# A change to a kernel

A Trainium2 kernel in raw Bass. Each change is traced through the code before it is run; then its result is given, and at the end why.

## The inputs

From the reference program:

~~~python
D_MODEL = 1024
BATCH = 1
SEQ = 256
DEPTH = 2
HEAD_DIM = 64
N_HEAD_SLOTS = D_MODEL // HEAD_DIM
MIX_WIDTH = N_HEAD_SLOTS * HEAD_DIM
HEADS_PER_MIXER = N_HEAD_SLOTS // 2
KV_HEADS = 2
GROUP = HEADS_PER_MIXER // KV_HEADS
HQ = HEADS_PER_MIXER * HEAD_DIM
KVW = KV_HEADS * HEAD_DIM
Q_BLOCK = 128
NSA_CMP_LEN = 32
NSA_CMP_STRIDE = 16
NSA_SEL_LEN = 64
NSA_SEL_TOP = 8
NSA_WINDOW = 512
NSA_FORCE = 1e4
SWA_WINDOW = 128
MOBA_BLOCK = 256
MOBA_TOP = 3
MOBA_Q_CHUNK = 32
REL_BUCKETS = 32
REL_MAX_DIST = 128
D_FF = ((8 * D_MODEL // 3 + 255) // 256) * 256
RMS_EPS = 1e-6
NEG = -1e30
AB_WIDTH = HQ + 6 * KVW + 3 * HEADS_PER_MIXER + HQ + 2 * KVW
CD_WIDTH = HQ + 2 * KVW + 3 * HQ
N_EVEN = (DEPTH + 1) // 2
N_ODD = DEPTH // 2
DEPTH_2 = 1
MIX_WIDTH_2 = D_MODEL
D_CONV = MIX_WIDTH_2 // 2
D_SSM = MIX_WIDTH_2 - D_CONV
CONV_HEAD_DIM = 64
CONV_HEADS = D_CONV // CONV_HEAD_DIM
CONV_WIDTH = 3
SSM_GROUP_CH = 16
SSM_GROUPS = D_SSM // SSM_GROUP_CH
SSM_STATE = 64
N_MOD = 9
def setup_inputs(seed=0):
    out = dict(first_inputs(seed))
    for name, value in second_inputs(seed + 1).items():
        if name != "x":
            out[name + "_2"] = value
    return out
def setup_inputs(seed=0):
    import zlib
    import numpy as np
    out = dict(_drawn_inputs(seed))
    spreads = {}
    factors = {'swa_sinks': 8.0,
     'b_mod_2': 3.171,
     'ffn1_norm_2': 8.0,
     'mix_norm_2': 3.829,
     'lambda_re_2': 64.0,
     'lambda_im_2': 29.6,
     'log_dt_2': 40.12,
     'ssm_b_re_2': 42.832,
     'ssm_b_im_2': 39.384,
     'ssm_c_re_2': 44.232,
     'ssm_c_im_2': 34.904,
     'glu_b_2': 56.613,
     'out_norm_conv_2': 35.513,
     'out_norm_ssm_2': 32.341,
     'ffn2_norm_2': 8.0}
    for name, (base, spread) in spreads.items():
        noise = np.random.default_rng([zlib.crc32(name.encode()), seed]).standard_normal(out[name].shape)
        drawn = base * np.exp(spread * noise) if base else spread * noise
        out[name] = __import__('jax').numpy.asarray(drawn.astype(out[name].dtype))
    for name, factor in factors.items():
        out[name] = (out[name] * factor).astype(out[name].dtype)
    return out
~~~

## The kernel

This version passes the check below. Parts that the changes do not touch are left out, as marked.

~~~python
import math
from contextlib import ExitStack
import numpy as np
import concourse.bass as bass
from concourse import mybir
NEG = -1e30
RAW, HL, AHEAD = 5, 6, 4
COLS, HALF = 2048, 1024
WORK0, NWORK = 4, 4
LNEXP = "natural_log_exp_and_others"
def small_items():
    return [("mb", 168), ("nw", 64), ("f1n", 8), ("mxn", 8), ("f2n", 8), ("fin", 8),
# ... lines 13 to 59 left out
    def up(self, *events, by=1):
        self.n += by
        for ev in events:
            self.value[ev] = self.n
        return self.sem, by
    def at(self, event):
        return self.sem, self.value.get(event, 1) if Tally.counting else self.value[event]
    def now(self):
        return self.sem, self.n
# ... lines 69 to 74 left out
    def wait_ge(self, sem, v):
        if v > self.met.get(id(sem), 0):
            self.met[id(sem)] = v
            self.e.wait_ge(sem, v)
class Banks:
# ... lines 80 to 83 left out
        self.idle, self.bank, self.before, self.holder = list(range(self.n)), {}, {}, {}
    def take(self, key):
        i = self.idle.pop(0)
        self.bank[key], self.before[key], self.holder[i] = i, self.holder.get(i), key
        return i
    def give(self, key):
        self.idle.append(self.bank[key])
class Walk:
    def __init__(self, plan, units, where, order):
        self.plan, self.units, self.where, self.order = plan, units, where, order
        self.at_unit = {u: n for n, u in enumerate(units)}
        self.place = sorted(self.at_unit[u] for u in order)
# ... lines 96 to 100 left out
    def catch_up(self, n, ahead=0):
        a = self.unit
        while self.unit < min(n + 1 + ahead, len(self.units)):
            j, h = self.units[self.unit]
            s = self.order.get((j, h))
            if j >= self.load or (s is not None and s >= HL and s - HL not in self.hl):
                assert self.unit > n
                break
            if h == 1:
                self.freed.add(j)
# ... lines 111 to 122 stand in the diff
            self.freed.add(j)
# ... lines 124 to 135 left out
def build(nc, xT, small, vecs, ssm, consts, firsts, WS, scratch, gates_out, out):
# ... lines 137 to 139 left out
    O = mybir.AluOpType
    F = mybir.ActivationFunctionType
# ... lines 142 to 148 left out
    order = {u: n for n, u in enumerate(u for u in units if plan[u[0]][0] == "w")}
    ctx = ExitStack()
    with ctx:
        def sb(name, shape, dt=fp32):
            return ctx.enter_context(nc.sbuf_tensor(name, shape, dt))
        def tally(name):
            return Tally(nc, ctx, name)
        PS = ctx.enter_context(nc.psum_tensor("PS", [128, 8, 512], fp32))
# ... lines 157 to 161 left out
        X = sb("X", [128, 2, 1024])
        TMP = sb("TMP", [128, 8, 256])
        SQ = sb("SQ", [128, 8, 256])
        HH = sb("HH", [128, 8, 256], f32r)
        HLo = sb("HLo", [128, 8, 256], f32r)
        nones = sb("nones", [128, 128])
# ... lines 168 to 170 left out
        MV = sb("MV", [128, 168])
        AV = sb("AV", [128, 8])
# ... lines 173 to 175 left out
        RS = sb("RS", [128, 4, 256])
        HDH = sb("HDH", [128, 3, 256], f32r)
        HDL = sb("HDL", [128, 3, 256], f32r)
        FB = sb("FB", [128, 1024])
        SC = sb("SC", [128, 13312])
        eps = sb("eps", [128, 2])
        NR = sb("NR", [128, 16])
        kint = sb("kint", [128, 16], i32)
        P, A, D, G = tally("pe_done"), tally("act_done"), tally("dve_done"), tally("pool_done")
        IN = [tally(f"chunk{i}") for i in range(RAW)]
        SMALL, XIN, FIRST, CONST = tally("small_in"), tally("x_in"), tally("first_in"), tally("const_in")
        CIN, C2IN, FIN = tally("c_in"), tally("cond_in"), tally("final_in")
        ROWOUT, ROWIN = tally("row_out"), tally("row_in")
# ... lines 189 to 191 left out
        banks = Banks(NWORK)
        HF, SIL = [FB[:, o:o + 512].rearrange("p (a n) -> p a n", a=2) for o in (0, 512)]
        def S(n):
            o, w = so[n]
            return SM[:, o:o + w]
        def C(n):
            o, w = co[n]
            return CN[:, o:o + w]
        def FI(n):
            return SC[:, 10752 + fo[n][0]:10752 + fo[n][0] + fo[n][1]]
        def bank(key):
            return PS[:, WORK0 + banks.bank[key], :]
        def acc_tile(n):
            return PS[:, n // 2, (n % 2) * 256:(n % 2) * 256 + 256]
        def acc_rows(qt):
            return PS[:, 2 * qt:2 * qt + 2, :].rearrange("p b n -> p (b n)")
        def turned(k):
            return PS[:, k % 4, k // 4 * 256:k // 4 * 256 + 256]
        def grow(tag):
            if tag in ("f0", "f1", "f3"):
                return FB[:, :]
            return SC[:, 7168:8192] if tag == "f2" else sqf[:, 0:1024]
        def junk(tag, qt):
            return sqf[:, 1024:2048] if qt == 0 else sqf[:, 0:1024] if tag in ("ab", "f0", "f1", "f3") else FB[:, :]
# ... lines 216 to 234 left out
        DUP = SC[:, 11904:12928].rearrange("p (s g n) -> p s g n", s=2, g=2)
# ... lines 236 to 244 left out
        wgh, wgl = [x[:, 0, 0:192].rearrange("p (k n) -> p k n", k=8) for x in (HDH, HDL)]
        gy = [flat(TMP[:, 4 * qt:4 * qt + 4, :]) for qt in range(2)]
# ... lines 247 to 252 stand in the diff
        def s_slot(tag, i):
# ... lines 254 to 304 left out
        def pe(e):
            w = Waits(e)
# ... lines 307 to 313 stand in the diff
                return D.at(("free", key)) if ("free", key) in D.value else A.at(("free", key))
            def take(key):
                i = banks.take(key)
                last = banks.before[key]
                if last is not None and last[0] != "idle":
                    w.wait_ge(*freed(last))
                return PS[:, WORK0 + i, :]
            def busy_wide(n):
                idle[0] += 1
                key = ("idle", idle[0])
                ps = take(key)
                for i in range(n):
                    mm(ps[:, :], HH[:, 0, 0:128], flat(HH[:, 0:2, :]), True, True)
                banks.give(key)
# ... lines 328 to 337 left out
            def weight(key, half):
                walk.weight(key, half)
                w.wait_ge(*D.at(("lo", order[where[key], half])))
                return split(key, half)
            def used(key, half):
# ... lines 343 to 351 stand in the diff
                w.wait_ge(*D.at(("hlo", tag, k)))
                return mm(o, wt[0], src[1], False, stop)
            def linear_fm(key, src, tag, kt, nt, prs=None):
                for pr in prs or range(nt // 2):
                    ps = take((key, pr))
                    for h in range(2):
                        half, t = (2 * pr + h) * 2 // nt, (2 * pr + h) % (nt // 2)
# ... lines 359 to 390 left out
            def rows(name, acts, k, wt, first, last, done, qts=(0, 1)):
                for qt in qts:
                    a = [x[:, k, qt * 128:qt * 128 + 128] for x in acts]
                    for h in range(2):
                        o, c = PS[:, 2 * qt + h, :], slice(h * 512, h * 512 + 512)
                        mm(o, a[0], wt[0][:, c], first, False)
                        mm(o, a[0], wt[1][:, c], False, False)
                        i = mm(o, a[1], wt[0][:, c], False, last)
                        if last and qt + h < 2:
                            i.then_inc(*P.up(("acc", name, 2 * qt + h)))
                if done:
                    i.then_inc(*P.up(("acc", name, 3), *done))
            def linear_out(name, ks):
                for k in ks:
                    key = (name, k // 2)
                    wt = weight(key, k % 2)
                    w.wait_ge(*A.at(("hh", name, k)))
                    w.wait_ge(*D.at(("hlo", name, k)))
                    rows(name, (HH, HLo), k, wt, k == 0, k == 7, [used(key, k % 2)])
            def total(ps, k, tag, first, last):
                w.wait_ge(*D.at(("total", tag, k)))
# ... lines 412 to 430 stand in the diff
                    wt = weight(key, j % 2)
                    w.wait_ge(*D.at(("hdl", tag, j)))
                    rows(tag, (HDH, HDL), j % 3, wt, j == 0, j == 21, [("down", tag, j), used(key, j % 2)])
                for j in range(22):
# ... lines 435 to 442 left out
                    for g, k in turns:
# ... lines 444 to 447 left out
                        if k == 7:
                            i.then_inc(*P.up(("in", tag, j), used(key, g)))
# ... lines 450 to 452 left out
                        mods(gcol + 8)
# ... lines 454 to 461 stand in the diff
                w.wait_ge(*A.at(("fm", tag)))
# ... lines 463 to 501 left out
            def out_half(name, ks, qt):
                for k in ks:
# ... lines 504 to 510 stand in the diff
            w.wait_ge(*FIRST.at("in"))
# ... lines 512 to 624 left out
            out_half("abo", (4, 5), 0)
# ... lines 626 to 635 stand in the diff
                values_only(("cd", 6 + i))
            keys_values(("cd", 8))
# ... lines 638 to 670 left out
            for i in range(6):
# ... lines 672 to 677 left out
                if i > 2:
                    values("cd", CD, i - 3)
            out_half("cdo", (0, 1, 2, 3, 4, 5), 0)
# ... lines 681 to 687 stand in the diff
                    ps = take(("turn", n, c))
# ... lines 689 to 694 left out
            def lags(j):
                if j == 11:
                    ps = take("kk")
                    w.wait_ge(*D.at(("cl", 2)))
                    for i in range(16):
                        o = ps[32 * (i % 4):32 * (i % 4) + 32, i // 4 * 96:i // 4 * 96 + 96]
                        for c in range(2):
                            x = mm(o, BB[0][:, c, i, :], CL[:, c, i, 0:3, :], i < 4 and c == 0, c == 1)
# ... lines 703 to 711 stand in the diff
                ps = [drive_bank(b).rearrange("p (u c t) -> p u c t", u=4, c=2) for b in range(4)]
                w.wait_ge(*A.at("u"))
                for u in range(4):
                    for c in range(2):
                        for n in range(4):
                            for b in range(4):
                                rows = slice(32 * b, 32 * b + 32)
# ... lines 719 to 762 left out
            linear_out("o2", range(4))
            ps = take(("xs", "ssmy"))
# ... lines 765 to 772 stand in the diff
            walk = Walk(plan, units, where, order)
            def fn(o, a, f, **k):
                return e.activation(o, a, f, **k)
            def high(us):
                for j, h in us:
                    if plan[j][0] == "w":
                        s = order[j, h]
                        w.wait_ge(*loaded(j))
# ... lines 781 to 788 stand in the diff
                w.wait_ge(*P.at(("sum", tag)))
# ... lines 790 to 815 stand in the diff
                parts(tag, 2 * i, PS[:, i, :].rearrange("p (a b) -> p a b", a=2))
            def evacuate(key, dst, ev, scale=1.0):
                w.wait_ge(*P.at(("lin", key, 0)))
                fn(dst, bank((key, 0)), F.Copy, scale=scale).then_inc(*A.up(("free", (key, 0)), ev))
# ... lines 820 to 827 left out
            def values_only(key, dst, ev):
# ... lines 829 to 831 left out
                fn(VT[:, :, dst:dst + 256], bank((key, 0)).rearrange("p (q n) -> p q n", q=2), F.Copy) \
                    .then_inc(*A.up(("free", (key, 0)), ev))
            def squares(tag, src, ready, n=8, SQ=SQ):
# ... lines 835 to 853 stand in the diff
                    key = (tag, "in", j)
                    high(walk.weight(key, 0))
# ... lines 856 to 868 left out
                    fn(SIL[:, j % 2, :], bank((key, 0))[:, 0:256], F.Silu).then_inc(*A.up(("sil", tag, j)))
# ... lines 870 to 872 left out
                    if j > 2:
                        w.wait_ge(*P.at(("down", tag, j - 3)))
# ... lines 875 to 882 stand in the diff
                    w.wait_ge(*P.at(("v", tag, i - 4)))
                fn(p_slot(tag, i), bank(("t", tag, i)), F.Copy).then_inc(*A.up(("free", ("t", tag, i))))
# ... lines 885 to 894 left out
            e.dma_start(X[:, :, :], xT).then_inc(*XIN.up("in", by=16))
            e.dma_start(SC[:, 10752:10752 + fw], firsts).then_inc(*FIRST.up("in", by=16))
            e.dma_start(CN[:, :], consts).then_inc(*CONST.up("in", by=16))
# ... lines 898 to 900 left out
            for q in range(2):
# ... lines 902 to 908 stand in the diff
                    o = 4608 + (hh * 4 + c) * 512
                    w.wait_ge(*P.at(("flip", hh, c)))
                    fn(SC[:, o:o + 512], bank(("flip", hh, c)), F.Copy) \
                        .then_inc(*A.up(("free", ("flip", hh, c)), ("bias", hh, c)))
# ... lines 913 to 957 left out
                    exps("ab", i, *AB[i])
# ... lines 959 to 972 left out
            for i in (2, 3):
                w.wait_ge(*P.at(("v", "ab", 11 + 2 * i)))
# ... lines 975 to 981 stand in the diff
                    w.wait_ge(*D.at("angle"))
                    fn(s1, r_, F.Sin, scale=0.5).then_inc(*A.up("sin"))
                    fn(c1, r_, F.Abs).then_inc(*A.up("abs"))
# ... lines 985 to 991 stand in the diff
                use(("cd", i), 1)
                evacuate(("cd", i), flat(FMT[:, 2 * i:2 * i + 2, :]), ("proj", "cd", i), 0.125 if i < 2 else 1.0)
# ... lines 994 to 1014 left out
            for n in range(6):
# ... lines 1016 to 1020 left out
                        exps("cd", i, *CD[i])
                high(walk.spare(2))
                two_stages(n)
# ... lines 1024 to 1035 stand in the diff
                    n, c = (j - 5) // 4, (j - 5) % 4
                    w.wait_ge(*P.at(("turn", n, c)))
                    fn(BT[:, c, n].rearrange("p u s -> p (u s)"), bank(("turn", n, c)), F.Copy) \
                        .then_inc(*A.up(("free", ("turn", n, c)), "bt"))
            def lags(j):
                if j == 0:
                    w.wait_ge(*SSMIN.at("c"))
                    fn(CL[:, 0, :, 0, :], CRAW[:, 0], F.Copy).then_inc(*A.up())
                    fn(CL[:, 1, :, 0, :], CRAW[:, 1], F.Copy, scale=-1.0).then_inc(*A.up("c0"))
                if j == 12:
                    w.wait_ge(*P.at("kk"))
                    w.wait_ge(*G.at("kt0"))
                    for b in range(4):
                        rows = slice(32 * b, 32 * b + 32)
# ... lines 1050 to 1056 stand in the diff
            for n in range(2):
                use(("in2", n), 0)
                use(("in2", n), 1)
                w.wait_ge(*P.at(("lin", ("in2", n), 0)))
                fn(U4[:, 2 * n:2 * n + 2].rearrange("p t j m -> p t m j"),
                   bank((("in2", n), 0)).rearrange("p (t m j) -> p t m j", t=2, j=4), F.Copy) \
                    .then_inc(*A.up(("free", (("in2", n), 0)), "u" if n else "u0"))
# ... lines 1064 to 1085 left out
            for pr in range(2):
                use(("glu", 0), pr)
                w.wait_ge(*P.at(("lin", ("glu", 0), pr)))
                for h in range(2):
                    j = 2 * pr + h
                    fn(Y[:, j, :], bank((("glu", 0), pr))[:, h * 256:(h + 1) * 256], F.Sigmoid,
                       bias=S("glub")[:, j:j + 1]).then_inc(*A.up(("sig", j), ("free", (("glu", 0), pr))))
# ... lines 1093 to 1096 left out
            for j in range(4):
# ... lines 1098 to 1107 stand in the diff
            def gemv(j, m, t):
# ... lines 1109 to 1117 left out
            def low(us):
                for j, h in us:
                    if plan[j][0] == "mod":
                        gemv(j, plan[j][1], h)
                    elif plan[j][0] == "w":
                        s = order[j, h]
# ... lines 1124 to 1131 stand in the diff
            def root(tag, slot):
                r, q, ps = RS[:, slot, :], RS[:, 2, :], bank(("xs", tag))
                w.wait_ge(*A.at(("rexp", tag)))
                e.scalar_tensor_tensor(q, ps[:, 0:256], 1e-6, r, O.add, O.mult).then_inc(*D.up(("free", ("xs", tag))))
                w.wait_ge(*D.now())
                e.scalar_tensor_tensor(q, q, -0.5, r, O.mult, O.mult).then_inc(*D.up())
                w.wait_ge(*D.now())
# ... lines 1139 to 1172 stand in the diff
                rest(7)
            def gate(tag, gcol, f, g):
                w.wait_ge(*D.now())
                if g is None:
                    e.tensor_scalar(GV[:, :], MV[:, gcol:gcol + 8], f, None, O.mult).then_inc(*D.up(("gv", tag)))
                else:
                    e.tensor_tensor(GV[:, :], MV[:, gcol:gcol + 8], g, O.mult).then_inc(*D.up(("gv", tag)))
            def parts(tag, k, src, n=2):
                w.wait_ge(*A.at(("hh", tag, k)))
                e.tensor_tensor(HLo[:, k:k + n, :], src, HH[:, k:k + n, :].bitcast(fp32), O.subtract) \
                    .then_inc(*D.up(*[("hlo", tag, k + i) for i in range(n)]))
            def out_parts(tag, i):
                parts(tag, 2 * i, PS[:, i, :].rearrange("p (a b) -> p a b", a=2))
# ... lines 1186 to 1217 stand in the diff
                    low(walk.weight(key, 0))
# ... lines 1219 to 1230 left out
                    e.tensor_tensor(HF[:, j % 2, :], SIL[:, j % 2, :], bank((key, 0))[:, 256:512], O.mult) \
                        .then_inc(*D.up(("hf", tag, j), ("free", (key, 0))))
                    w.wait_ge(*A.at(("hdh", tag, j)))
                    e.tensor_tensor(HDL[:, j % 3, :], HF[:, j % 2, :], HDH[:, j % 3, :].bitcast(fp32), O.subtract) \
                        .then_inc(*D.up(("hdl", tag, j)))
                    if j == 12:
                        gate(after, *row)
                    if j > 1:
# ... lines 1239 to 1246 stand in the diff
                s3 = s_slot(tag, i).rearrange("p (h k) -> p h k", h=nh)
# ... lines 1248 to 1259 left out
            def biased(tag, i, q0, ktile, vcol, bh, b, gate, sink, last, qt, nh, h0):
# ... lines 1261 to 1269 left out
                for n in range(nh):
                    e.tensor_tensor_reduce(s3[:, n, :], bank(("s", tag, i))[:, n * kw:(n + 1) * kw],
                                           BI[:, bh + h0 + n, bo:bo + kw], 1.0,
                                           sk[:, n:n + 1] if sink else eps[:, 1:2], O.add, O.max, m[:, n:n + 1]) \
                        .then_inc(*D.up(("free", ("s", tag, i))))
                w.wait_ge(*D.now())
                if sink:
                    e.tensor_tensor(ex, sk, m, O.subtract).then_inc(*D.up())
                    w.wait_ge(*D.now())
# ... lines 1279 to 1285 stand in the diff
            for n in range(6):
                use(("ab", n), 0)
                use(("ab", n), 1)
            pe2 = S("pe").unsqueeze(2).unsqueeze(3).to_broadcast([128, 16, 2, 15])
            def cmp_windows(s):
                w.wait_ge(*DUPED.at("in"))
                for hp in range(2):
                    rows = slice(hp * 64, hp * 64 + 64)
                    src = DUP[rows, s, 0, :]
# ... lines 1295 to 1355 left out
            use(("abo", 0), 0)
            use(("abo", 0), 1)
# ... lines 1358 to 1365 stand in the diff
                    e.tensor_scalar(o, a, x, None, f).then_inc(*D.up(*ev))
# ... lines 1367 to 1390 left out
            def rates():
# ... lines 1392 to 1420 left out
                yield tt(d2, nr, S("lim"), O.mult)
                yield tt(qi, qi, d2, O.subtract)
# ... lines 1423 to 1430 stand in the diff
            def stick_scores(g):
# ... lines 1432 to 1444 left out
                    e.tensor_tensor(zm[:, i, :], zm[:, i, :], bank(("sc", g, i))[:, 0:384], O.add) \
# ... lines 1446 to 1453 left out
            for n in range(6):
# ... lines 1455 to 1460 left out
                low(walk.spare(2))
# ... lines 1462 to 1470 stand in the diff
                yield tt(t1, x, qrb, O.mult)
# ... lines 1472 to 1491 left out
            def outputs():
# ... lines 1493 to 1499 left out
                for u in range(4):
                    yield e.tensor_scalar(KT[:, u, 3, :], C("ident"), S("ssmd")[:, u:u + 1], None, O.mult) \
# ... lines 1502 to 1512 stand in the diff
                af, bf, vf = sqf[:, 0:512], sqf[:, 512:1024], sqf[:, 1024:1536]
# ... lines 1514 to 1542 left out
                e.tensor_tensor(z, x, bank((key, 0)), O.mult).then_inc(*D.up(("free", (key, 0))))
# ... lines 1544 to 1590 left out
            for j in range(4):
# ... lines 1592 to 1605 stand in the diff
            w = Waits(e)
# ... lines 1607 to 1706 left out
        for engine in (pe, act, dve, pool, sp):
# ... lines 1708 to 1754 left out
def kernel(**inputs):
# ... lines 1756 to 1772 left out
    ab = f["w_in_ab"][0]
    cd = f["w_in_cd"][0]
    abo, cdo = f["w_out_ab"][0], f["w_out_cd"][0]
    abo = np.concatenate([abo[pairs], abo[512 + pairs]])
    cdo = np.concatenate([cdo[pairs], cdo[512:]])
# ... lines 1778 to 1786 left out
    for j, (kind, key) in enumerate(plan):
# ... lines 1788 to 1791 left out
        elif key[0] in ("ab", "cd", "in2"):
            m, cs = {"ab": (ab, abc), "cd": (cd, cdc), "in2": (in2, i2c)}[key[0]]
            a = m[:, np.concatenate(cs)[key[1] * 256:key[1] * 256 + 256]]
            a = fm(a) if key in (("ab", 7), ("cd", 6), ("cd", 7)) else tiles(a)
        elif key[0] in ("abo", "cdo", "o2"):
# ... lines 1797 to 1854 left out
~~~

## The check

Each version is built for the chip and then run in the instruction-level simulator with its race detector on. The run must end, and the outputs must be finite and agree with the reference within bounds. A version can fail by a data race, a semaphore race, a deadlock, NaN or inf, wrong values, a read of memory that it has not written, or a refusal by the build. The simulator fills memory that was never written with NaN and refuses most reads of bytes that still belong to an earlier tile.

## Change 1, to the kernel above

~~~diff
--- before.py
+++ after.py
@@ -111,12 +111,12 @@
                 self.more()
             self.unit += 1
         return self.units[a:self.unit]
-    def weight(self, key, half):
+    def weight(self, key, half, ahead=AHEAD):
         j = self.where[key]
         n = self.at_unit[j, half]
         if self.plan[j][0] == "raw":
             return self.catch_up(n)
-        return self.catch_up(n, self.place[min(self.order[j, half] + AHEAD, len(self.place) - 1)] - n)
+        return self.catch_up(n, self.place[min(self.order[j, half] + ahead, len(self.place) - 1)] - n)
     def done(self, key, half):
         j = self.where[key]
         if self.plan[j][0] == "raw":
@@ -247,6 +247,8 @@
         dg = RS[:, 2, :].rearrange("p (q n) -> p q n", q=2)
         s_, v_, z_, q_, r_n = [NR[:, 2 * i:2 * i + 2] for i in range(5)]
         h_ = NR[:, 12:16]
+        cols = [slice(0, 1), slice(1, 2), slice(0, 2)]
+        first_key = {t: (t, "in", 0) if t[0] == "f" else (t, 0) for t in ("f0", "cd", "f1", "f2", "in2", "f3")}
         tab = S("tab")
         vbs = [SC[0:8, 11648 + 384 * q:12032 + 384 * q] for q in range(2)]
         H2 = [(HH[:, k, :], HLo[:, k, :]) for k in range(8)]
@@ -307,7 +309,6 @@
             walk = Walk(plan, units, where, order)
             idle = [0]
             opened = set()
-            unturned = {(tag, k) for tag in ("ab", "f0", "cd", "f1", "f2", "in2", "f3") for k in range(4, 8)}
             def mm(o, l, r, start, stop):
                 return e.matmul(o, l, r, start=start, stop=stop, skip_group_check=True)
             def freed(key):
@@ -343,9 +344,6 @@
                 walk.done(key, half)
                 return "unit", order[where[key], half]
             def mm3(o, wt, src, k, start, stop, tag):
-                if k < 4 and (tag, k + 4) in unturned:
-                    unturned.remove((tag, k + 4))
-                    turn_rows(tag, k + 4)
                 w.wait_ge(*A.at(("hh", tag, k)))
                 mm(o, wt[0], src[0], start, False)
                 mm(o, wt[1], src[0], False, False)
@@ -412,19 +410,25 @@
                 x = mm(ps[:, 0:256], means2[:, :], SQ[:, k, :], first, last)
                 if last:
                     x.then_inc(*P.up(("sum", tag)))
-            def modulate(tag, sc, fill=0):
+            def modulate(tag, sc, fill=(0, 0, 0)):
                 mods(sc + 8)
-                busy_wide(fill)
-                for k in range(4):
-                    turn_rows(tag, k)
-            def turn_rows(tag, k):
-                if k > 3:
-                    w.wait_ge(*D.at(("tmp", tag, k - 4)))
                 for qt in range(2):
-                    w.wait_ge(*D.at(("dg", tag, qt)))
-                    i = mm(turned(k)[:, qt * 128:qt * 128 + 128], X[:, qt, k * 128:k * 128 + 128], dg[:, qt, :],
-                           k < 4 and qt == 0, True)
-                i.then_inc(*P.up(("xt", tag, k)))
+                    busy_wide(fill[qt])
+                    if tag == "ab":
+                        w.wait_ge(*XIN.at("in"))
+                        w.wait_ge(*CONST.at("in"))
+                    else:
+                        w.wait_ge(*D.at(("x", tag, qt)))
+                        w.wait_ge(*D.at(("gy", tag, 3)))
+                        if tag not in ("in2", "f3"):
+                            w.wait_ge(*A.at(("sq", tag, 2)))
+                    for k in range(8):
+                        e.transpose(turned(k)[:, qt * 128:qt * 128 + 128], X[:, qt, k * 128:k * 128 + 128], C("ident"))
+                busy_wide(fill[2])
+                ps = take(("rb", tag))
+                w.wait_ge(*D.at(("dg", tag)))
+                mm(ps[:, 0:256], nones[:, :], RS[:, 2, :], True, True).then_inc(*P.up(("rb", tag)))
+                banks.give(("rb", tag))
             def ffn(tag, slow, gcol):
                 def down(j):
                     key = (tag, "dn", j // 2)
@@ -454,8 +458,13 @@
                     banks.give((key, 0))
                     if j > 1:
                         down(j - 2)
-                down(20)
-                down(21)
+                key = (tag, "dn", 10)
+                wts = [weight(key, h) for h in range(2)]
+                for qt in range(2):
+                    for j in (20, 21):
+                        w.wait_ge(*D.at(("hdl", tag, j)))
+                        rows(tag, (HDH, HDL), j % 3, wts[j % 2], False, j == 21,
+                             [("down", tag, j), used(key, j % 2)] if qt else [], (qt,))
             def scores(tag, U_, p):
                 pair = (2 * p, 2 * p + 1)
                 ps = [take(("s", tag, i)) for i in pair]
@@ -504,7 +513,7 @@
                     key = (name, k // 2)
                     wt = weight(key, k % 2)
                     w.wait_ge(*A.at(("hh", name, k)))
-                    w.wait_ge(*D.at(("hlo", name, k | 1 if qt == 0 and k > 3 else 3 if qt == 0 else 7)))
+                    w.wait_ge(*D.at(("hlo", name, 7 if qt else max(k, 3))))
                     rows(name, (HH, HLo), k, wt, k == 0, k == 7, [used(key, k % 2)] if qt else [], (qt,))
             walk.catch_up(walk.at_unit[3, 1])
             w.wait_ge(*SMALL.at("in"))
@@ -626,10 +635,10 @@
             out_half("abo", (0, 1), 1)
             out_half("abo", (6, 7), 0)
             out_half("abo", range(2, 8), 1)
-            modulate("f0", 32, 24)
+            modulate("f0", 32, (8, 4, 4))
             ffn("f0", lambda j: None, 40)
             opened.clear()
-            modulate("cd", 56, 24)
+            modulate("cd", 56, (8, 4, 4))
             for i in range(6):
                 linear_fm(("cd", i), H2, "cd", 8, 2)
             for i in range(2):
@@ -681,7 +690,7 @@
             out_half("cdo", (0, 1), 1)
             out_half("cdo", (6, 7), 0)
             out_half("cdo", range(2, 8), 1)
-            modulate("f1", 80, 24)
+            modulate("f1", 80, (8, 4, 4))
             def turn(j):
                 if j in (5, 6, 9, 10, 13, 14, 17, 18):
                     n, c = (j - 5) // 4, (j - 5) % 4
@@ -703,9 +712,9 @@
                     x.then_inc(*P.up("kk"))
                     banks.give("kk")
             ffn("f1", turn, 88)
-            modulate("f2", 104, 24)
+            modulate("f2", 104, (8, 4, 4))
             ffn("f2", lags, 112)
-            modulate("in2", 128, 16)
+            modulate("in2", 128, (0, 8, 4))
             def drive():
                 for b in (0, 1):
                     take(("drive", b))
@@ -765,8 +774,9 @@
             for k in (0, 2):
                 total(ps, k, "ssmy", k == 0, k == 2)
             banks.give(("xs", "ssmy"))
-            linear_out("o2", range(4, 8))
-            modulate("f3", 152, 16)
+            out_half("o2", range(4, 8), 0)
+            out_half("o2", range(4, 8), 1)
+            modulate("f3", 152, (0, 8, 4))
             ffn("f3", lambda j: None, 160)
         def act(e):
             w = Waits(e)
@@ -781,8 +791,8 @@
                         if s >= HL:
                             w.wait_ge(*P.at(("unit", s - HL)))
                         fn(HI[:, s % HL, :], raw_half(j, h), F.Copy).then_inc(*A.up(("hi", s)))
-            def use(key, half):
-                high(walk.weight(key, half))
+            def use(key, half, ahead=AHEAD):
+                high(walk.weight(key, half, ahead))
                 walk.done(key, half)
             def root(tag, slot):
                 r, z = RS[:, slot, :], RS[:, 3, :]
@@ -790,26 +800,28 @@
                 fn(z, bank(("xs", tag))[:, 0:256], F.Ln, bias=eps[:, 0:1]).then_inc(*A.up())
                 w.wait_ge(*A.now())
                 fn(r, z, F.Exp, scale=-0.5).then_inc(*A.up(("rexp", tag)))
-            def row_sums(tag, src, ready):
+            def row_sums(tag, qt, ready):
                 w.wait_ge(*A.now())
-                for qt in range(2):
-                    w.wait_ge(*ready(qt))
-                    fn(junk(tag, qt), src(qt), F.Square, accum_out=s_[:, qt:qt + 1]).then_inc(*A.up(("s", tag)))
+                w.wait_ge(*ready)
+                fn(junk(tag, qt), X[:, qt, :], F.Square, accum_out=s_[:, qt:qt + 1]).then_inc(*A.up(("s", tag, qt)))
+            def first_root(tag, q):
+                c = cols[q]
                 w.wait_ge(*A.now())
                 w.wait_ge(*G.at("consts"))
-                first_root(tag)
-            def first_root(tag):
-                fn(z_, s_, F.Ln, bias=eps[:, 0:1], scale=1.0 / 1024).then_inc(*A.up())
+                fn(z_[:, c], s_[:, c], F.Ln, bias=eps[:, 0:1], scale=1.0 / 1024).then_inc(*A.up())
                 w.wait_ge(*A.now())
-                fn(r_n, z_, F.Exp, scale=-0.5).then_inc(*A.up(("rexp", tag)))
-            def new_x(tag):
-                return lambda qt: D.at(("x", tag, qt))
-            def modulate(tag, sh, sc, ready=None):
+                fn(r_n[:, c], z_[:, c], F.Exp, scale=-0.5).then_inc(*A.up(("rexp", tag, q)))
+            def modulate(tag, sh, sc):
                 high(walk.mods(sc + 8))
-                row_sums(tag, lambda qt: X[:, qt, :], ready or new_x(tag))
+                for qt in range(2):
+                    row_sums(tag, qt, XIN.at("in") if tag == "ab" else D.at(("x", tag, qt)))
+                first_root(tag, 2)
+                w.wait_ge(*P.at(("rb", tag)))
+                fn(RS[:, 3, :], bank(("rb", tag))[:, 0:256], F.Copy).then_inc(*A.up(("free", ("rb", tag))))
                 for k in range(8):
                     w.wait_ge(*D.at(("tmp", tag, k)))
-                    fn(HH[:, k, :], TMP[:, k, :], F.Copy).then_inc(*A.up(("hh", tag, k)))
+                    fn(HH[:, k, :], TMP[:, k, :], F.Identity, bias=MV[:, sh + k:sh + k + 1]) \
+                        .then_inc(*A.up(("hh", tag, k)))
             def parts(tag, k, src, n=2):
                 fn(HH[:, k:k + n, :], src, F.Copy).then_inc(*A.up(*[("hh", tag, k + i) for i in range(n)]))
             def out_parts(tag, i):
@@ -835,19 +847,22 @@
                 for k in range(n):
                     w.wait_ge(*ready(k))
                     fn(SQ[:, k, :], src(k), F.Square).then_inc(*A.up(("sq", tag, k)))
-            def add_normed(tag, name):
+            def add_normed(tag, name, qt):
                 w.wait_ge(*A.now())
-                for b in (1, 0, 3, 2):
+                for b in (2 * qt + 1, 2 * qt):
                     w.wait_ge(*P.at(("acc", name, b)))
                     if b % 2 == 0:
                         w.wait_ge(*D.at(("gy", tag, b)))
-                    fn(junk(tag, b // 2)[:, b % 2 * 512:b % 2 * 512 + 512], PS[:, b, :], F.Square, accum_out=h_[:, b:b + 1]) \
-                        .then_inc(*A.up(("sq", tag, b), ("s", tag + "y")))
-                w.wait_ge(*D.at(("v", tag + "y")))
-                first_root(tag + "y")
-            def linear_out(name, ks=range(8)):
+                    fn(junk(tag, qt)[:, b % 2 * 512:b % 2 * 512 + 512], PS[:, b, :], F.Square, accum_out=h_[:, b:b + 1]) \
+                        .then_inc(*A.up(("sq", tag, b), ("s", tag + "y", qt)))
+                w.wait_ge(*D.at(("v", tag + "y", qt)))
+                first_root(tag + "y", qt)
+            def linear_out(name, ks, beyond=0):
                 for k in ks:
-                    use((name, k // 2), k % 2)
+                    use((name, k // 2), k % 2, min(AHEAD, 7 - k + beyond))
+            def next_weights(tag):
+                for half in range(2):
+                    high(walk.weight(first_key[tag], half, 0))
             def ffn(tag, slow, gcol):
                 e.preload_act_table_set("silu_and_others")
                 for j in range(22):
@@ -875,8 +890,8 @@
                     fn(HDH[:, j % 3, :], HF[:, j % 2, :], F.Copy).then_inc(*A.up(("hdh", tag, j)))
                     if j > 1:
                         use((tag, "dn", (j - 2) // 2), j % 2)
-                use((tag, "dn", 10), 0)
-                use((tag, "dn", 10), 1)
+                use((tag, "dn", 10), 0, 3)
+                use((tag, "dn", 10), 1, 2)
             def moved(tag, i):
                 w.wait_ge(*P.at(("t", tag, i)))
                 if i > 3:
@@ -902,7 +917,7 @@
                 w.wait_ge(*P.at(("tab", q)))
                 fn(vbs[q], bank(("tab", q))[0:8, 0:384], F.Copy).then_inc(*A.up(("free", ("tab", q))))
             high(walk.catch_up(walk.at_unit[4, 1]))
-            modulate("ab", 0, 8, lambda qt: XIN.at("in"))
+            modulate("ab", 0, 8)
             fn(HDH[:, 0, 0:192], S("gate"), F.Copy).then_inc(*A.up("gatew"))
             def flip(hh):
                 for c in range(4):
@@ -975,7 +990,9 @@
                 out_parts("abo", i)
             e.preload_act_table_set(LNEXP)
             linear_out("abo", range(2, 8))
-            add_normed("f0", "abo")
+            add_normed("f0", "abo", 0)
+            next_weights("f0")
+            add_normed("f0", "abo", 1)
             modulate("f0", 24, 32)
             def angles(j):
                 if j == 10:
@@ -985,7 +1002,8 @@
                     w.wait_ge(*D.at("cosarg"))
                     fn(c1, c1, F.Sin).then_inc(*A.up("cos"))
             ffn("f0", angles, 40)
-            add_normed("cd", "f0")
+            add_normed("cd", "f0", 0)
+            add_normed("cd", "f0", 1)
             modulate("cd", 48, 56)
             for i in range(6):
                 use(("cd", i), 0)
@@ -1024,12 +1042,13 @@
             w.wait_ge(*P.at(("v", "cd", 5)))
             for i in range(4):
                 out_parts("cdo", i)
-            e.preload_act_table_set(LNEXP)
-            linear_out("cdo")
-            add_normed("f1", "cdo")
             w.wait_ge(*C2IN.at("cond"))
             fn(CB[:, :], CB[:, :], F.Silu).then_inc(*A.up("cact"))
             e.preload_act_table_set(LNEXP)
+            linear_out("cdo", range(8))
+            add_normed("f1", "cdo", 0)
+            next_weights("f1")
+            add_normed("f1", "cdo", 1)
             modulate("f1", 72, 80)
             def turn(j):
                 if j in (5, 6, 9, 10, 13, 14, 17, 18):
@@ -1050,7 +1069,8 @@
                         fn(KT[rows, :, 0:3, rows], bank("kk")[rows, 0:384].rearrange("p (u l n) -> p u l n", u=4, l=3),
                            F.Copy).then_inc(*A.up(("free", "kk"), "kk"))
             ffn("f1", turn, 88)
-            add_normed("f2", "f1")
+            add_normed("f2", "f1", 0)
+            add_normed("f2", "f1", 1)
             modulate("f2", 96, 104)
             ffn("f2", lags, 112)
             modulate("in2", 120, 128)
@@ -1098,10 +1118,12 @@
                 w.wait_ge(*D.at(("yn", j)))
                 w.wait_ge(*P.at(("lin", ("glu", 0), 1)))
                 parts("o2", 4 + j, Y[:, j:j + 1, :], n=1)
-            linear_out("o2", range(4, 8))
+            linear_out("o2", range(4, 8), 2)
             modulate("f3", 144, 152)
             ffn("f3", lambda j: None, 160)
-            row_sums("end", lambda qt: X[:, qt, :], new_x("end"))
+            for qt in range(2):
+                row_sums("end", qt, D.at(("x", "end", qt)))
+                first_root("end", qt)
         def dve(e):
             w = Waits(e)
             walk = Walk(plan, units, where, order)
@@ -1124,8 +1146,8 @@
                         w.wait_ge(*A.at(("hi", s)))
                         e.tensor_tensor(LO[:, s % HL, :], raw_half(j, h), HI[:, s % HL, :].bitcast(fp32),
                                         O.subtract).then_inc(*D.up(("lo", s)))
-            def use(key, half):
-                low(walk.weight(key, half))
+            def use(key, half, ahead=AHEAD):
+                low(walk.weight(key, half, ahead))
                 walk.done(key, half)
             def mods(col):
                 low(walk.mods(col))
@@ -1139,34 +1161,38 @@
                 e.scalar_tensor_tensor(r, q, 1.5, r, O.add, O.mult).then_inc(*D.up())
                 w.wait_ge(*D.now())
                 return r
-            def row_root(tag):
-                w.wait_ge(*A.at(("s", tag)))
-                w.wait_ge(*D.now())
-                e.tensor_scalar(v_, s_, 1.0 / 1024, 1e-6, O.mult, O.add).then_inc(*D.up())
-                w.wait_ge(*A.at(("rexp", tag)))
-                w.wait_ge(*D.now())
-                e.tensor_tensor(q_, v_, r_n, O.mult).then_inc(*D.up())
-                w.wait_ge(*D.now())
-                e.scalar_tensor_tensor(q_, q_, -0.5, r_n, O.mult, O.mult).then_inc(*D.up())
-                w.wait_ge(*D.now())
-                e.scalar_tensor_tensor(r_n, q_, 1.5, r_n, O.add, O.mult).then_inc(*D.up())
-                w.wait_ge(*D.now())
-            def modulate(tag, sh, sc, gain):
+            def mean(tag, q):
+                w.wait_ge(*A.at(("s", tag, min(q, 1))))
+                w.wait_ge(*D.now())
+                e.tensor_scalar(v_[:, cols[q]], s_[:, cols[q]], 1.0 / 1024, 1e-6, O.mult, O.add).then_inc(*D.up())
+            def row_root(tag, q):
+                v, q_q, r = [x[:, cols[q]] for x in (v_, q_, r_n)]
+                w.wait_ge(*A.at(("rexp", tag, q)))
+                w.wait_ge(*D.now())
+                e.tensor_tensor(q_q, v, r, O.mult).then_inc(*D.up())
+                w.wait_ge(*D.now())
+                e.scalar_tensor_tensor(q_q, q_q, -0.5, r, O.mult, O.mult).then_inc(*D.up())
+                w.wait_ge(*D.now())
+                e.scalar_tensor_tensor(r, q_q, 1.5, r, O.add, O.mult).then_inc(*D.up())
+                w.wait_ge(*D.now())
+            def factors(sc, gain):
                 mods(sc + 8)
                 w.wait_ge(*D.now())
                 e.scalar_tensor_tensor(AV[:, :], MV[:, sc:sc + 8], 1.0, gain, O.add, O.mult).then_inc(*D.up())
-                row_root(tag)
+            def modulate(tag, sh):
+                mean(tag, 2)
+                row_root(tag, 2)
                 w.wait_ge(*CONST.at("in"))
                 for qt in range(2):
-                    e.tensor_scalar(dg[:, qt, :], C("ident"), r_n[:, qt:qt + 1], None, O.mult) \
-                        .then_inc(*D.up(("dg", tag, qt)))
+                    e.tensor_scalar(dg[:, qt, :], C("ident"), r_n[:, qt:qt + 1], -1.0, O.mult, O.mult) \
+                        .then_inc(*D.up(("dg", tag)))
                 def rest(k):
                     w.wait_ge(*A.at(("hh", tag, k)))
-                    e.tensor_tensor(HLo[:, k, :], TMP[:, k, :], HH[:, k, :].bitcast(fp32), O.subtract) \
-                        .then_inc(*D.up(("hlo", tag, k)))
+                    e.scalar_tensor_tensor(HLo[:, k, :], TMP[:, k, :], MV[:, sh + k:sh + k + 1],
+                                           HH[:, k, :].bitcast(fp32), O.add, O.subtract).then_inc(*D.up(("hlo", tag, k)))
                 for k in range(8):
-                    w.wait_ge(*P.at(("xt", tag, k)))
-                    e.tensor_scalar(TMP[:, k, :], turned(k), AV[:, k:k + 1], MV[:, sh + k:sh + k + 1], O.mult, O.add) \
+                    w.wait_ge(*A.at(("free", ("rb", tag))))
+                    e.scalar_tensor_tensor(TMP[:, k, :], turned(k), AV[:, k:k + 1], RS[:, 3, :], O.mult, O.mult) \
                         .then_inc(*D.up(("tmp", tag, k)))
                     if k:
                         rest(k - 1)
@@ -1186,32 +1212,47 @@
             def total(tag, k, SQ=SQ):
                 w.wait_ge(*A.at(("sq", tag, k + 1)))
                 e.tensor_tensor(SQ[:, k, :], SQ[:, k, :], SQ[:, k + 1, :], O.add).then_inc(*D.up(("total", tag, k)))
-            def gated_rows(tag, name, qt):
+            def gated_rows(tag, name, qt, normed):
                 w.wait_ge(*ROWIN.at(("grow", tag)))
-                w.wait_ge(*P.at(("acc", name, 2 * qt + 1)))
-                e.tensor_tensor(gy[qt], acc_rows(qt), grow(tag), O.mult).then_inc(*D.up())
-            def add_normed(tag, name):
-                w.wait_ge(*ROWIN.at(("grow", tag)))
-                for b in range(4):
+                for b in (2 * qt, 2 * qt + 1):
                     w.wait_ge(*P.at(("acc", name, b)))
-                    if b % 2:
+                    if b % 2 and normed:
                         w.wait_ge(*A.at(("sq", tag, b)))
                     c = slice(b % 2 * 512, b % 2 * 512 + 512)
-                    e.tensor_tensor(gy[b // 2][:, c], PS[:, b, :], grow(tag)[:, c], O.mult).then_inc(*D.up(("gy", tag, b)))
-                w.wait_ge(*A.at(("s", tag + "y")))
-                e.tensor_tensor(s_, h_[:, 0:4:2], h_[:, 1:4:2], O.add).then_inc(*D.up(("v", tag + "y")))
-                row_root(tag + "y")
-                for qt in range(2):
-                    e.scalar_tensor_tensor(X[:, qt, :], gy[qt], r_n[:, qt:qt + 1], X[:, qt, :], O.mult, O.add) \
-                        .then_inc(*D.up(("x", tag, qt)))
+                    e.tensor_tensor(gy[qt][:, c], PS[:, b, :], grow(tag)[:, c], O.mult).then_inc(*D.up(("gy", tag, b)))
+            def own_norm(tag, qt):
+                w.wait_ge(*A.at(("s", tag + "y", qt)))
+                e.tensor_tensor(s_[:, cols[qt]], h_[:, 2 * qt:2 * qt + 1], h_[:, 2 * qt + 1:2 * qt + 2], O.add) \
+                    .then_inc(*D.up(("v", tag + "y", qt)))
+                mean(tag + "y", qt)
+            def new_rows(tag, qt):
+                e.scalar_tensor_tensor(X[:, qt, :], gy[qt], r_n[:, qt:qt + 1], X[:, qt, :], O.mult, O.add) \
+                    .then_inc(*D.up(("x", tag, qt)))
+            def add_normed(tag, name, sc, gain, early):
+                factors(sc, gain)
+                gated_rows(tag, name, 0, True)
+                own_norm(tag, 0)
+                row_root(tag + "y", 0)
+                if early:
+                    new_rows(tag, 0)
+                    next_weights(tag)
+                gated_rows(tag, name, 1, True)
+                own_norm(tag, 1)
+                if not early:
+                    new_rows(tag, 0)
+                row_root(tag + "y", 1)
+                new_rows(tag, 1)
             def add_gated(tag, name):
                 for qt in range(2):
-                    gated_rows(tag, name, qt)
+                    gated_rows(tag, name, qt, False)
                     w.wait_ge(*D.now())
                     e.tensor_tensor(X[:, qt, :], X[:, qt, :], gy[qt], O.add).then_inc(*D.up(("x", tag, qt)))
-            def linear_out(name, ks=range(8)):
+            def linear_out(name, ks, beyond=0):
                 for k in ks:
-                    use((name, k // 2), k % 2)
+                    use((name, k // 2), k % 2, min(AHEAD, 7 - k + beyond))
+            def next_weights(tag):
+                for half in range(2):
+                    low(walk.weight(first_key[tag], half, 0))
             def ffn(tag, later, steps, after, row):
                 for j in range(22):
                     key = (tag, "in", j)
@@ -1239,8 +1280,8 @@
                         use((tag, "dn", (j - 2) // 2), j % 2)
                 for _ in later:
                     pass
-                use((tag, "dn", 10), 0)
-                use((tag, "dn", 10), 1)
+                use((tag, "dn", 10), 0, 3)
+                use((tag, "dn", 10), 1, 2)
             def scaled(tag, i, q0, ktile, vcol, bh, b, gate, sink, last, qt, nh, h0):
                 nn = n_slot(i)
                 sm, gg, ex = nn[:, 4:4 + nh], nn[:, 8:8 + nh], nn[:, 12:12 + nh]
@@ -1279,7 +1320,8 @@
                 e.tensor_scalar(m, m, -1.0, None, O.mult).then_inc(*D.up(("m", tag, i)))
             low(walk.catch_up(walk.at_unit[3, 1]))
             low(walk.catch_up(walk.at_unit[4, 1]))
-            modulate("ab", 0, 8, S("nw")[:, 0:8])
+            factors(8, S("nw")[:, 0:8])
+            modulate("ab", 0)
             w.wait_ge(*A.at("gatew"))
             e.tensor_tensor(HDL[:, 0, 0:192], S("gate"), HDH[:, 0, 0:192].bitcast(fp32), O.subtract) \
                 .then_inc(*D.up("gatew"))
@@ -1358,8 +1400,8 @@
             out_parts("abo", 2)
             out_parts("abo", 3)
             linear_out("abo", range(2, 8))
-            add_normed("f0", "abo")
-            modulate("f0", 24, 32, S("nw")[:, 16:24])
+            add_normed("f0", "abo", 32, S("nw")[:, 16:24], True)
+            modulate("f0", 24)
             def ts(o, a, x, y, f, g=None, ev=()):
                 w.wait_ge(*D.now())
                 if g is None:
@@ -1423,8 +1465,8 @@
                 yield tt(qr, qr, d1, O.mult)
                 yield tt(qi, qi, d1, O.mult, ev=["rates"])
             ffn("f0", rates(), 4, "cd", (40, 1.0, S("nw")[:, 24:32]))
-            add_normed("cd", "f0")
-            modulate("cd", 48, 56, S("nw")[:, 32:40])
+            add_normed("cd", "f0", 56, S("nw")[:, 32:40], False)
+            modulate("cd", 48)
             for i in range(9):
                 use(("cd", i), 0)
                 use(("cd", i), 1)
@@ -1462,9 +1504,9 @@
                 two_stages(n)
             for i in range(4):
                 out_parts("cdo", i)
-            linear_out("cdo")
-            add_normed("f1", "cdo")
-            modulate("f1", 72, 80, S("nw")[:, 48:56])
+            linear_out("cdo", range(8))
+            add_normed("f1", "cdo", 80, S("nw")[:, 48:56], True)
+            modulate("f1", 72)
             def times(o, x, qr, qi, turn, ev):
                 t1, t2 = [states(tmpf[:, o:o + 1024]) for o in (0, 1024)]
                 qrb, qib = [q.unsqueeze(1).unsqueeze(3).to_broadcast([128, 2, 16, 32]) for q in (qr, qi)]
@@ -1502,11 +1544,12 @@
                         .then_inc(*D.up())
                 yield tt(KT[:, :, 0, :], KT[:, :, 0, :], KT[:, :, 3, :], O.add, ev=["kt"])
             ffn("f1", inputs(), 1, "f2", (88, 1.0, S("nw")[:, 56:64]))
-            add_normed("f2", "f1")
-            modulate("f2", 96, 104, S("f1n"))
+            add_normed("f2", "f1", 104, S("f1n"), False)
+            modulate("f2", 96)
             ffn("f2", outputs(), 1, "in2", (112, 0.5, None))
+            factors(128, S("mxn"))
             add_gated("in2", "f2")
-            modulate("in2", 120, 128, S("mxn"))
+            modulate("in2", 120)
             cv = S("conv").rearrange("p (k t) -> p k t", k=3)
             def scan(b4):
                 ps, t = drive_bank(b4).rearrange("p (i c t) -> p i c t", i=4, c=2), TB[:, b4:16:4]
@@ -1592,14 +1635,16 @@
                 e.scalar_tensor_tensor(Y[:, j, :], Y[:, j, :], S("ons")[:, j:j + 1], r, O.mult, O.mult) \
                     .then_inc(*D.up(("yn", j)))
                 parts("o2", 4 + j, Y[:, j:j + 1, :], n=1)
-            linear_out("o2", range(4, 8))
+            linear_out("o2", range(4, 8), 2)
+            factors(152, S("f2n"))
             add_gated("f3", "o2")
-            modulate("f3", 144, 152, S("f2n"))
+            modulate("f3", 144)
             ffn("f3", iter(()), 0, "end", (160, 0.5, None))
             add_gated("end", "f3")
-            row_root("end")
             w.wait_ge(*FIN.at("in"))
             for qt in range(2):
+                mean("end", qt)
+                row_root("end", qt)
                 e.scalar_tensor_tensor(gy[qt], X[:, qt, :], r_n[:, qt:qt + 1], SC[:, 1024:2048], O.mult, O.mult) \
                     .then_inc(*D.up(("result", qt)))
         def pool(e):
~~~

### Trace

1. Hunks in order.
 - `Walk.weight` gains `ahead`.
 - `cols` and `first_key` are added; `unturned` and its hook in `mm3` go.
 - PE `modulate` now transposes raw X into `turned(k)` (banks 0-3), then runs one matmul `nones` x `RS[:, 2, :]` into a work bank `("rb", tag)`.
 - PE `ffn` ends with j=20,21 split by qt. `out_half` changes its `hlo` index. Fills become triples. The second half of `o2` goes through `out_half`.
 - ACT: `use(ahead)`, `row_sums` and `first_root` per column, copy of rb to `RS[:, 3, :]`, HH through Identity with bias `MV`, `add_normed` per qt, `next_weights`, `cact` moved ahead of `cdo`.
 - DVE: `mean`, `row_root`, `factors`, `dg` with -1.0, TMP from `turned(k)*AV*RS[:, 3]`, HLo with the shift, and `add_normed` in halves, early or late.

2. Do the transposes meet readers of banks 0-3? PE waits `D.at(("x", tag, qt))`, `D.at(("gy", tag, 3))` and `A.at(("sq", tag, 2))`. ACT squares in the order 1, 0, 3, 2, so sq 2 is its last bank read. DVE's gy 3 is its last. For in2 and f3 ACT squares no banks, and gy 3 is raised by `gated_rows(..., False)`. For ab nothing was in the banks from these readers, and X and ident are awaited. Nothing accumulates across the transposes, so `has_written` does not matter to them. DVE reads `turned(k)` only after `A free rb`, which follows `P rb`, and matmuls complete in program order on TensorE. Banks 0-3 are quiet by then.

3. Is the value right? dg is -r on the diagonal, and out[p, n] = sum over k of nones[k, p]*dg[k, n]. With nones = -1 this is +r in every partition; its memset stands in left-out lines, and the name with the -1.0 points to -1. TMP = X^T * A * r. HH rounds TMP + shift, and HLo is (TMP + shift) - HH. The sum equals the old modulation. Identity is a filler function in the table sets, and bias is a [128,1] SBUF operand. DVE takes one PSUM tensor, `turned(k)`, and one SBUF tensor, which is legal.

4. RS slots. Slot 2 is written by dg, read by PE, and rewritten only after rb came back. Slot 3 is ACT's z in `root` and now the rb copy. The next ACT write to slot 3 in `modulate` follows a `P rb` that itself follows a later `D dg`, after the old TMP reads. No overlap.

5. Statistics for f0, qt 0. ACT: `h_[:, 1]`, then, after gy 0, `h_[:, 0]`; event ("s","f0y",0) keeps the later value. DVE: gy 0; gy 1 after sq 1; then s_[:, 0] from h_[:, 0:1] + h_[:, 1:2]. `mean` waits D.now, then writes v_[:, 0]. ACT waits `v`, writes z_ and r_n column 0. `row_root` waits `("rexp", "f0y", 0)`. Qt 1 uses columns 2, 3 and column 1. ACT overwrites s_[:, 0] in `row_sums` only after `x` 0, which follows DVE's read. `first_root(tag, 2)` rewrites both r_n columns after `x` 1. `mean(tag, 2)` waits `min(q, 1)` = 1, the last sum. For "end", both engines go 0 then 1.

6. Can the late variant lose r_n[:, 0]? For cd, `new_rows(tag, 0)` comes after qt 1's `own_norm`. ACT's first_root for qt 1 writes only column 1. The gy halves are separate TMP ranges, and `row_root` waits D.now for both. It holds.

7. PE end of `ffn`. Both halves of dn10 are taken first, with no `used` between. Half 1 at order s needs s-6 done, an earlier unit. Rows: j=20, qt 0, no increment; j=21, qt 0 gives acc 0, acc 1. j=20, qt 1 sets acc 3 and down 20; j=21, qt 1 gives acc 2, then acc 3 again with the last value. Readers of acc 3 get the last value. HDH slots are 20%3=2 and 21%3=0, not rewritten before down 21.

8. ACT and DVE look-ahead at dn10: ahead 3 then 2, both ending two halves into the next tag. Call dn10 half 0 idx: idx+3 needs unit idx-3, used before PE's tail. For abo at orders a..a+7, `next_weights` makes a+8 and a+9, needing a+2 and a+3, which PE releases in its qt 1 pass without needing them. For o2: k=4 reaches o+8, k=5 and later reach o+9, needing o+2 and o+3, both done by `linear_out("o2", range(4))`. PE's k=7 needs o+1. No cycle.

9. `out_half` hlo: at qt 0, k=4 waits hlo 4, whose value is that of 5, since `out_parts` raises both at once. For o2 each k has its own increment, and qt 1 waits 7.

10. DVE calls `factors` before gy, so `mods(sc + 8)` runs before ACT gets gy. Could a mod unit sit behind a weight whose HI ACT makes only in `next_weights`? That would deadlock. For cd and f2 ACT has already gone two halves into the next tag. For f0 and f1 it has stopped at the out projection's last half. The plan's order and `Walk.mods` are left out, so this is unsettled. The second conditioning needs `cact`; ACT now makes it before `linear_out("cdo")`, thus before it waits on gy, which removes the printed form of that cycle. What gates the `C2IN` load is also left out.

11. Banks: each `busy_wide` takes and returns a work bank, even with fill 0. Four takes per modulate cover all four. Earlier holders are freed before ACT and DVE enter `modulate`, where printed. `("free", ("rb", tag))` is raised on A, which `freed` falls back to. HH read by the fills is rewritten only after `tmp`, after rb.

12. Junk and gy areas: `junk(tag, qt)` keeps its ranges, with `A.now()` before each reuse. AV is written by `factors` after D.now, and its earlier readers are on DVE and finished.

13. Weighing: no printed line fails. The riskiest new access is the PE transpose into banks 0-3, closed by the waits on gy 3 and sq 2. What remains is a deadlock through the early `mods` or `C2IN`, resting on unseen plan order. The forecast is that the version passes.

Verdict before the run: it passes the check (chance of passing: 70 in 100).

### Result

The version passed the check. It also gave the right result on a Trainium2 chip.

## Why change 1 passed

A near version failed with a data race:

~~~text
PsumBankConflict: PSUM bank conflict (core 0): DVE READ(PS) and the earlier PE WRITE(PS) both use PSUM bank 2, partitions 0-31, and nothing orders them: the earlier instruction is PE instruction #817 and engine DVE is only synchronized with PE instructions through #799.
Prior Instruction I-994 :  PE Matmult out=[dt.float32@PS_set+1280:[[4096, 128], [1, 128]]] in=[dt.float32@CN_set:[[655, 128], [1, 128]], dt.float32@X_set+768:[[2048, 128], [1, 128]]] start_tensor_calc=True stop_tensor_calc=True is_transpose=True tile_size=(128, 128) tile_position=(0, 0) 
[cut]
~~~

From that version to this one:

~~~diff
--- before.py
+++ after.py
@@ -420,4 +420,7 @@
                     else:
                         w.wait_ge(*D.at(("x", tag, qt)))
+                        w.wait_ge(*D.at(("gy", tag, 3)))
+                        if tag not in ("in2", "f3"):
+                            w.wait_ge(*A.at(("sq", tag, 2)))
                     for k in range(8):
                         e.transpose(turned(k)[:, qt * 128:qt * 128 + 128], X[:, qt, k * 128:k * 128 + 128], C("ident"))
~~~

The place most likely to break is the PE transpose into `turned(k)`. That view uses `PS[:, k % 4, ...]`, so the eight transposes for row half 0 touch all of banks 0 to 3. In `add_normed` with `early` true, DVE raises `("x", tag, 0)` through `new_rows(tag, 0)` before `gated_rows(tag, name, 1, True)` reads banks 2 and 3. `add_gated` also raises it before its reads for half 1. Waiting for `x` alone therefore leaves those reads open.

The near version did exactly that. Its message names PE writing `PS_set+1280` from `X_set+768`. 1280 is 2*512+256, and 768 is 6*128, so this is `turned(6)` for half 0, in bank 2. The DVE read of bank 2 is likely the `gy` 2 multiply.

`w.wait_ge(*D.at(("gy", tag, 3)))` puts all four DVE reads first. ACT squares in the order 1, 0, 3, 2, and `gy` 3 waits only for `sq` 3, so the square of bank 2 needs the separate `A.at(("sq", tag, 2))`. For in2 and f3 no square reads the banks.

The deciding rule is the PSUM page's: two engines on one bank and quadrant need ordering, even at different addresses. The message reports the same conflict.

The trace in hindsight. The forecast was right. Step 2 decided it, naming both waits as covering the last DVE and ACT reads of banks 0 to 3. It did not spell out that `x` 0 is raised before `gy` 2 and 3 in the early order, which is why the waits are needed.

Step 3 rested on the unprinted fill of `nones`; the correct values settle that the product has the right sign. Step 10 rested on the left-out plan, `Walk.mods` and the gate of the `C2IN` load; the run ended, so no deadlock lies there for this plan. Step 11 rested partly on left-out holders of the work banks, and no conflict was reported.

To carry over. When a PE write to PSUM is moved ahead to start on one half of the rows, list every bank its view covers and check that the awaited event follows the last read of each bank by every other engine, not just the production of the operand.
